# A change to a kernel

A Trainium2 kernel in Tile. Each change is traced through the code before it is run; then its result is given, and at the end why.

## The inputs

From the reference program:

~~~python
D_MODEL = 1024
BATCH = 1
SEQ = 1024
DEPTH = 1
DEC_BATCH = 8
DEC_SEQ = 16
PAST_LEN = 512
CHUNK = 64
EPS = 1e-6
A_CHUNK = 128
A_GROUPS = 8
A_WIDTH = D_MODEL
A_GDIM = A_WIDTH // A_GROUPS
B_HEADS = 4
B_DK = 256
B_DV = 512
B_QK = B_HEADS * B_DK
B_V = B_HEADS * B_DV
ROPE_BASE = 10000.0
SPLITS = (A_WIDTH, 2 * A_WIDTH, 2 * A_WIDTH + B_QK, 2 * A_WIDTH + 2 * B_QK,
          2 * A_WIDTH + 2 * B_QK + B_V, 2 * A_WIDTH + 2 * B_QK + 2 * B_V)
IN_COLS = 2 * A_WIDTH + 2 * B_QK + 2 * B_V + 2 * D_MODEL
P_HEADS = 8
P_NKEYS = 128
P_EXPERTS = P_NKEYS * P_NKEYS
P_DKEY = 256
P_HALF = P_DKEY // 2
P_TOPK = 16
P_BLOCK = 256
kernel_name = "hybrid_sgu_retention_peer_stream_step"
_drawn_inputs = setup_inputs
def setup_inputs(seed: int = 0) -> dict:
    key = jax.random.key(seed)
    ks = jax.random.split(key, 21)
    f = jnp.float32
    nrm = lambda k, shape, scale: jax.random.normal(k, shape, f) * scale
    return {
        "x_prompt": nrm(ks[0], (BATCH, SEQ, D_MODEL), 1.0),
        "x_sample": nrm(ks[1], (DEC_BATCH, DEC_SEQ, D_MODEL), 1.0),
        "state_ret": nrm(ks[2], (DEPTH, DEC_BATCH, B_HEADS, B_DK, B_DV), 0.1),
        "w_in": nrm(ks[3], (DEPTH, D_MODEL, IN_COLS), D_MODEL ** -0.5),
        "w_s": nrm(ks[4], (DEPTH, A_GROUPS, A_CHUNK, A_CHUNK), A_CHUNK ** -0.5),
        "b_s": 1.0 + nrm(ks[5], (DEPTH, A_GROUPS, A_CHUNK), 0.02),
        "g_sgu": 1.0 + nrm(ks[6], (DEPTH, A_WIDTH), 0.02),
        "w_proj_a": nrm(ks[7], (DEPTH, A_WIDTH, D_MODEL), A_WIDTH ** -0.5),
        "w_proj_b": nrm(ks[8], (DEPTH, B_V, D_MODEL), B_V ** -0.5),
        "b_gate": nrm(ks[9], (DEPTH, 2 * D_MODEL), 0.01),
        "w_out": nrm(ks[10], (DEPTH, D_MODEL, D_MODEL), D_MODEL ** -0.5),
        "g_mix": 1.0 + nrm(ks[11], (DEPTH, D_MODEL), 0.02),
        "g_ffn": 1.0 + nrm(ks[12], (DEPTH, D_MODEL), 0.02),
        "w_query": nrm(ks[13], (DEPTH, D_MODEL, P_HEADS * P_DKEY), D_MODEL ** -0.5),
        "sub_keys_1": nrm(ks[14], (DEPTH, P_NKEYS, P_HALF), P_HALF ** -0.5),
        "sub_keys_2": nrm(ks[15], (DEPTH, P_NKEYS, P_HALF), P_HALF ** -0.5),
        "expert_u": nrm(ks[16], (DEPTH, P_EXPERTS, D_MODEL), D_MODEL ** -0.5),
        "expert_v": nrm(ks[17], (DEPTH, P_EXPERTS, D_MODEL), D_MODEL ** -0.5),
        "g_final": 1.0 + nrm(ks[18], (D_MODEL,), 0.02),
    }
def setup_inputs(seed=0):
    import zlib
    import numpy as np
    out = dict(_drawn_inputs(seed))
    spreads = {}
    factors = {'b_s': 8.0,
     'g_sgu': 2.759,
     'b_gate': 8.0,
     'g_ffn': 8.0,
     'w_query': 4.169,
     'sub_keys_1': 4.204,
     'sub_keys_2': 4.248,
     'expert_u': 4.605,
     'expert_v': 4.128,
     'g_final': 2.899}
    for name, (base, spread) in spreads.items():
        noise = np.random.default_rng([zlib.crc32(name.encode()), seed]).standard_normal(out[name].shape)
        drawn = base * np.exp(spread * noise) if base else spread * noise
        out[name] = __import__('jax').numpy.asarray(drawn.astype(out[name].dtype))
    for name, factor in factors.items():
        out[name] = (out[name] * factor).astype(out[name].dtype)
    return out
~~~

## The kernel

This version passes the check below. Parts that the changes do not touch are left out, as marked.

~~~python
from contextlib import ExitStack
from itertools import chain
import concourse.bass as bass
import concourse.tile as tile
from concourse import mybir
from concourse._compat import with_exitstack
F32 = mybir.dt.float32
F32R = mybir.dt.float32r
BF16 = mybir.dt.bfloat16
I32 = mybir.dt.int32
U32 = mybir.dt.uint32
AF = mybir.ActivationFunctionType
OP = mybir.AluOpType
AX = mybir.AxisListType
P = 128
D = 1024
KD = D // P
NTILE = 9
HEADS, DK, DV = 4, 256, 512
PH, NKEYS, TOPK = 8, 128, 16
HK = PH * TOPK
NB, LS = 8, 16
PAST = 512
EPS = 1e-6
GAMMA = [1.0 - 2.0 ** (-5.0 - h) for h in range(HEADS)]
U_IN, U_PA, U_PB, U_OUT, U_Q, N_UNITS = 0, 80, 88, 104, 112, 128
C_GMIX, C_GSGU, C_BG, C_GFFN, C_SK1, C_SK2 = 0, 8, 16, 32, 40, 168
N_VEC = 296
K_KDP, K_EPP, K_DMP, K_TRI, K_IOTA, K_ID = 0, 4, 8, 520, 648, 776
N_CST = 904
S_KDS, S_EPS, S_DMS, S_TRS = 0, 32, 36, 548
N_SMP = 676
GROUPS = [[0, 1], [2, 3, 4, 5], [6, 7, 8]]
GATHER, DENSE = [0, 1, 2, 6, 7], [3, 4, 5, 8]
EARLY = [0, 1, 8]
TD = len(DENSE) * P
EC = 4
LT = 16
BE = 8
@with_exitstack
def step_kernel(ctx: ExitStack, tc: tile.TileContext, x, state, wall, wst, bs, rows, vec, cst, smp, cosd, sind, euv,
                eud, evd,
                y_p, y_s, st_p, st_s, sgu_s):
    nc = tc.nc
    const = ctx.enter_context(tc.tile_pool(name="const", bufs=1))
    dr = ctx.enter_context(tc.tile_pool(name="dr", bufs=1, space=bass.MemoryType.DRAM))
    peer = ctx.enter_context(tc.tile_pool(name="peer", bufs=1))
    act = ctx.enter_context(tc.tile_pool(name="act", bufs=1))
    trunk_sb, trunk_ps = ExitStack(), ExitStack()
    wp = trunk_sb.enter_context(tc.tile_pool(name="wp", bufs=2))
    gp = trunk_ps.enter_context(tc.tile_pool(name="gp", bufs=2, space=bass.MemoryType.PSUM))
    sp = trunk_ps.enter_context(tc.tile_pool(name="sp", bufs=4, space=bass.MemoryType.PSUM))
    mm, tr = nc.tensor.matmul, nc.tensor.transpose
    cs = const.tile([P, N_CST], F32, name="cs")
    nc.sync.dma_start(cs, cst)
    vc = const.tile([P, N_VEC], F32, name="vc")
    nc.sync.dma_start(vc, vec)
    ident = cs[:, K_ID:K_ID + P]
    sk = [vc[:, C_SK1:C_SK1 + P], vc[:, C_SK2:C_SK2 + P]]
    hb = const.tile([P, 16], F32, name="hb")
    nc.vector.tensor_scalar(hb, vc[:, C_BG:C_BG + 16], 0.5, None, op0=OP.mult)
    epst = const.tile([P, 1], F32, name="epst")
    nc.vector.memset(epst, EPS)
    xsp, tsp, ssp = [], [], []
    for i in range(NTILE):
        xsp.append(dr.tile([P, D], F32, name=f"xsp{i}"))
        tsp.append(dr.tile([P, D], F32, name=f"tsp{i}"))
        ssp.append(dr.tile([P, PH, 2 * P], F32, name=f"ssp{i}"))
    pdr = dr.tile([NKEYS // BE, P, TD // LT, BE * LT], F32, name="pdr")
    iota = const.tile([P, TOPK], BF16, name="iota")
    nc.scalar.mul(iota, cs[:, K_IOTA:K_IOTA + TOPK], -1.0)
    stsp = [dr.tile([P, 2, DV], F32, name=f"stsp{h}") for h in range(HEADS)]
    order = []
    for g in range(len(GROUPS)):
        for h in range(HEADS):
            for b in (8 + h, 12 + h, 16 + 2 * h, 17 + 2 * h, 24 + 2 * h, 25 + 2 * h):
# ... lines 77 to 85 left out
        order += [U_OUT + i for i in range(8)] + [U_Q + i for i in range(16)]
    per = len(order) // len(GROUPS)
    NRAW, NPART, NBK = 3, 4, 2
    GB = 4
    MIX = 3
    wst_ = {"take": 0, "load": 0, "split": 0}
    raws, parts = {}, {}
    n_raw = lambda n: 2 * GB + MIX if n < per - 2 else NRAW
    pair = None
    def load(n):
        nonlocal pair
        if n < per - 2 and n % 3 < 2:
            if n % 3 == 0:
                pair = peer.tile([P, 2, 4, 256], F32, name="gat", bufs=GB)
            t = pair[:, n % 3]
        else:
            t = wp.tile([P, 4, 256], F32, name="wraw", bufs=NRAW)
        nc.sync.dma_start(t, wall[order[n]])
        return t
    def take():
        n = wst_["take"]
        wst_["take"] += 1
        while wst_["split"] < min(n + 3, len(order)):
            s = wst_["split"]
            while wst_["load"] < min(s + n_raw(wst_["load"]), len(order)):
                l = wst_["load"]
                raws[l] = load(l)
                wst_["load"] += 1
            hi, lo = (wp.tile([P, 4, 256], F32R, name=n, bufs=NPART) for n in ("whi", "wlo"))
# ... lines 115 to 118 left out
    def products(w, a):
        return [(w[0], a[0]), (w[1], a[0]), (w[0], a[1])]
    late = []
    def store(out, src, after=2):
        late.append([after, out, src])
    def flush(all_=False):
        for e in late:
            e[0] -= 1
        while late and (all_ or late[0][0] <= 0):
            _, out, src = late.pop(0)
            nc.sync.dma_start(out, src)
    def mm_us(n):
        return n / 2400.0
    def col(t, k, T):
        return t[k // 2][:, k % 2, :T] if isinstance(t, list) else t[:, k, :T]
    def gemm_f(acts, T, base, nk=2):
        ps = gp.tile([P, 2, 512], F32, name="gps")
        for kh in range(nk):
            u, w = take()
            assert u == base + kh, (u, base, kh)
            for c in range(2):
                for k in range(4):
                    pr = products([t[:, k, c * P:(c + 1) * P] for t in w], [col(t, kh * 4 + k, T) for t in acts])
                    for j, (x, y) in enumerate(pr):
                        mm(ps[:, c, :T], x, y, start=kh == 0 and k == 0 and j == 0,
                           stop=kh == nk - 1 and k == 3 and j == len(pr) - 1)
            yield 8 * len(pr) * mm_us(T)
        return ps[:, :, :T]
    def gemm_t(acts, nt, base):
        ps = gp.tile([P, 4, 256], F32, name="gps")
        for kh in range(2):
            u, w = take()
            assert u == base + kh, (u, base, kh)
            for i in range(nt):
                last = i % 2 == 1 or i == nt - 1
                for k in range(4):
                    pr = products([t[:, k] for t in w], [t[:, kh * 4 + k, i * P:(i + 1) * P] for t in acts])
                    for j, (x, y) in enumerate(pr):
                        mm(ps[:, i], y, x, start=kh == 0 and k == 0 and j == 0 and i % 2 == 0,
                           stop=kh == 1 and k == 3 and j == len(pr) - 1 and last)
            yield 4 * nt * len(pr) * mm_us(256)
        return ps[:, :nt]
    def split(parts, src, scale=None):
        if scale is None:
            nc.scalar.copy(parts[0], src)
        else:
            nc.scalar.activation(parts[0], src, AF.Copy, scale=scale)
        if scale is None:
            nc.vector.tensor_tensor(parts[1], src, parts[0].bitcast(F32), op=OP.subtract)
        else:
            nc.vector.scalar_tensor_tensor(parts[1], src, scale, parts[0].bitcast(F32), op0=OP.mult, op1=OP.subtract)
    def sumsq(src, dst):
        junk = gp.tile([P, D], F32, name="gps")
        nc.scalar.activation(junk, src, AF.Square, accum_out=dst)
    def rstd_of(r, ssq, n, bias):
        nc.scalar.activation(r, ssq, AF.Sqrt, scale=1.0 / n, bias=bias)
        nc.vector.reciprocal(r, r)
    def pair_tiles(pool, T, tag, k=KD):
        return [pool.tile([P, k, T], F32R, name=f"{tag}{j}", tag=f"{tag}{j}") for j in range(2)]
    hTs = {}
    def front(gi, pl):
        tl = GROUPS[gi]
        nt = len(tl)
        xt = pl.tile([P, nt, D], F32, name="xt")
        ss = pl.tile([P, 4], F32, name="fss")
        junk = pl.tile([P, D], BF16, name="fjunk")
        for i, t in enumerate(tl):
            nc.sync.dma_start(xt[:, i], x[t])
        yield
        for i in range(nt):
            nc.scalar.activation(junk, xt[:, i], AF.Square, accum_out=ss[:, i:i + 1])
            rstd_of(ss[:, i:i + 1], ss[:, i:i + 1], D, epst)
            nc.scalar.activation(xt[:, i], xt[:, i], AF.Copy, scale=ss[:, i:i + 1])
            if i % 2:
                yield
        hT = hTs[gi] = pair_tiles(act, nt * P, "h")
        for k in range(KD):
            ps = sp.tile([P, 512], F32, name="sps")
            for i in range(nt):
                tr(ps[:, i * P:(i + 1) * P], xt[:, i, k * P:(k + 1) * P], ident)
            split([t[:, k] for t in hT], ps[:, :nt * P], vc[:, C_GMIX + k:C_GMIX + k + 1])
            if k % 2:
                yield
    def trunk(gi):
        tl = GROUPS[gi]
        nt = len(tl)
        T = nt * P
        sample = tl[0] == 0
        if gi == 0:
            with tc.tile_pool(name="p0", bufs=1) as pl:
                for _ in front(0, pl):
                    pass
        hT = hTs[gi]
        with tc.tile_pool(name="pm", bufs=1) as pm:
            pb = pm.tile([P, KD, T], F32, name="pb")
            with tc.tile_pool(name="p1", bufs=1) as pl:
                yield from retention(pl, tl, nt, T, sample, hT, pb)
            with tc.tile_pool(name="p2", bufs=1) as pl:
                mT = yield from gating(pl, tl, nt, T, sample, hT, pb)
        with tc.tile_pool(name="p3", bufs=1) as py:
            tT = pair_tiles(py, T, "y")
            rs = py.tile([P, 4], F32, name="rs")
            with tc.tile_pool(name="p4", bufs=1) as pl:
                unit = yield from project(pl, tl, nt, T, mT, tT, rs)
                flush(True)
            with tc.tile_pool(name="p5", bufs=1) as pl:
                yield from query(gi, pl, tl, nt, T, tT, rs, unit)
                flush(True)
    NSB, SBA = 10, 4
    def retention(pl, tl, nt, T, sample, hT, pb):
        cosT = pl.tile([P, T], F32, name="cosT")
        sinT = pl.tile([P, T], F32, name="sinT")
        nc.sync.dma_start(cosT, cosd[:, tl[0] * P:tl[0] * P + T])
        nc.sync.dma_start(sinT, sind[:, tl[0] * P:tl[0] * P + T])
        cos2 = cosT[:, None, :].to_broadcast([P, 2, T])
        sin2 = sinT[:, None, :].to_broadcast([P, 2, T])
        if sample:
            cm = pl.tile([P, S_TRS], F32, name="cm")
            nc.sync.dma_start(cm, smp[:, :S_TRS])
            Sbs = {}
            def load_state(n):
                for m in range(n if n > SBA - 1 else 0, min(n + 1, HEADS * NB * 2)):
                    Sbs[m] = pl.tile([P, DV], F32, name="Sb", bufs=NSB)
                    j, c = divmod(m, 2)
                    nc.sync.dma_start(Sbs[m], state[j % NB, j // NB, c * P:(c + 1) * P])
            load_state(SBA - 1)
            qm = pl.tile([P, 2, NB, 2 * LS], F32, name="qm")
            nc.vector.memset(qm, 0.0)
        def rotary(ps, name):
            a = pl.tile([P, 2, T], F32, name=name)
            b = pl.tile([P, 2, T], F32, name="rot", tag="sg")
            nc.vector.tensor_tensor(a, ps, cos2, op=OP.mult)
            nc.vector.tensor_tensor(b, ps, sin2, op=OP.mult)
            nc.vector.tensor_tensor(a[:, 0], a[:, 0], b[:, 1], op=OP.subtract)
            nc.vector.tensor_tensor(a[:, 1], a[:, 1], b[:, 0], op=OP.add)
            return a
        def finish(o):
            ybT = pair_tiles(pl, T, "y", 4)
            for i in range(nt):
                ps = sp.tile([P, 4, P], F32, name="sps")
                for k in range(4):
                    tr(ps[:, k], o[:, i, k * P:(k + 1) * P], ident)
                split([t[:, :, i * P:(i + 1) * P] for t in ybT], ps)
            return ybT
        def merge_b(ybT, h, o=None):
            for cb in range(4):
                dst = pb[:, 2 * cb:2 * cb + 2]
                if h == HEADS - 1:
                    th = pl.tile([P, 2, T], F32, name="th", tag="sg")
                    ps = yield from gemm_f(hT, T, U_IN + 2 * (36 + cb))
                    for c in range(2):
                        j = 8 + 2 * cb + c
                        nc.scalar.activation(th[:, c], ps[:, c], AF.Tanh, scale=0.5, bias=hb[:, j:j + 1])
                ybT = ybT or finish(o)
                ps = yield from gemm_f(ybT, T, U_PB + 4 * cb + h, 1)
                if h == 0:
                    nc.scalar.copy(dst, ps)
                else:
                    nc.vector.tensor_tensor(dst, ps, dst, op=OP.add)
                if h == HEADS - 1:
                    nc.vector.scalar_tensor_tensor(dst, th, 1.0, dst, op0=OP.add, op1=OP.mult)
        pend = None
        for h in range(HEADS):
            ps = yield from gemm_f(hT, T, U_IN + 2 * (8 + h))
            if h:
                ybT = finish(pend)
            q = rotary(ps, "q")
            kk = rotary((yield from gemm_f(hT, T, U_IN + 2 * (12 + h))), "kk")
            v = pl.tile([P, nt, DV], F32, name="v")
            for j in range(2):
                ps = yield from gemm_t(hT, nt, U_IN + 2 * (16 + 2 * h + j))
                nc.scalar.copy(v[:, :, j * 256:(j + 1) * 256], ps)
            scs, kts = {}, {}
            def score(i):
# ... lines 293 to 295 left out
                sc = scs[i] = pl.tile([P, P], F32, name="sc", bufs=2)
                kt = kts[i] = pl.tile([P, 256], F32, name="kt", bufs=2)
                ps = sp.tile([P, 512], F32, name="sps")
                for c in range(2):
                    mm(ps[:, :P], kk[:, c, cols], q[:, c, cols], start=c == 0, stop=c == 1)
                for c in range(2):
                    tr(ps[:, P * (1 + c):P * (2 + c)], kk[:, c, cols], ident)
                dm, m0 = (cm, S_DMS + h * P) if tl[i] == 0 else (cs, K_DMP + h * P)
                nc.vector.tensor_tensor(sc, ps[:, :P], dm[:, m0:m0 + P], op=OP.mult)
                if tl[i] == 0:
                    nc.scalar.copy(kt, ps[:, P:3 * P])
                    for c in range(2):
                        qv = q[:, c, cols].rearrange("p (b a l) -> p b a l", a=2, l=LS)
                        dv = qm[:, c].rearrange("p (b a) m -> p b a m", a=2)
                        for a in range(2):
                            nc.vector.tensor_copy(dv[:, :, a, a * LS:(a + 1) * LS], qv[:, :, a])
                else:
                    nc.scalar.activation(kt, ps[:, P:3 * P], AF.Copy, scale=cs[:, K_KDP + h:K_KDP + h + 1])
            score(0)
            yield 0.6
            ss = pl.tile([P, 4], F32, name="ss", bufs=2)
            S = None
            if tl[0] > 1:
                S = pl.tile([P, 2, DV], F32, name="S")
                nc.sync.dma_start(S, stsp[h])
            for i, t in enumerate(tl):
                score(i + 1)
                sc, kt = scs.pop(i), kts.pop(i)
                cols = slice(i * P, (i + 1) * P)
                po = sp.tile([P, DV], F32, name="sps")
                if t == 0:
                    mm(po, sc, v[:, i], start=True, stop=False)
                    vs = [pl.tile([P, DV], F32R, name=f"vs{j}") for j in range(2)]
                    split(vs, v[:, i])
                    for b in range(NB):
                        c0 = S_KDS + h * NB + b
                        for c in range(2):
                            load_state(2 * (h * NB + b) + c + SBA)
                            Sb = Sbs.pop(2 * (h * NB + b) + c)
                            kb = [pl.tile([P, P], F32R, name=f"kb{j}", bufs=2) for j in range(2)]
                            split(kb, kt[:, c * P:(c + 1) * P], cm[:, c0:c0 + 1])
                            pu = sp.tile([P, DV], F32, name="sps")
                            for j, (x, y) in enumerate(products(kb, vs)):
                                mm(pu, x, y, start=j == 0, stop=j == 2)
                            r = 2 * LS * (b // 2)
                            mm(po[r:r + 2 * LS], qm[:, c, b], Sb, start=False, stop=b % 2 == 1 and c == 1)
                            nc.vector.scalar_tensor_tensor(Sb, Sb, GAMMA[h] ** LS, pu, op0=OP.mult, op1=OP.add)
                            nc.gpsimd.dma_start(st_s[b, h, c * P:(c + 1) * P], Sb)
                        yield 3.5
                else:
                    mm(po, sc, v[:, i], start=True, stop=S is None)
                    pus = []
                    for c in range(2):
                        pu = sp.tile([P, DV], F32, name="sps")
                        mm(pu, kt[:, c * P:(c + 1) * P], v[:, i], start=True, stop=True)
                        pus.append(pu)
                    if S is not None:
                        for c in range(2):
                            mm(po, q[:, c, cols], S[:, c], start=False, stop=c == 1)
# ... lines 355 to 357 left out
                    else:
                        S = pl.tile([P, 2, DV], F32, name="S")
# ... lines 360 to 363 left out
                nc.scalar.activation(po, po, AF.Square, accum_out=ss[:, i:i + 1])
            if tl[-1] == NTILE - 1:
                store(st_p[h].rearrange("(c p) v -> p c v", p=P), S)
            elif S is not None:
                store(stsp[h], S)
            rr = pl.tile([P, 4], F32, name="rr", bufs=2)
            n0 = int(sample)
            if sample:
                rstd_of(rr[:, :1], ss[:, :1], DV, cm[:, S_EPS + h:S_EPS + h + 1])
            rstd_of(rr[:, n0:nt], ss[:, n0:nt], DV, cs[:, K_EPP + h:K_EPP + h + 1])
            for j in range(2):
                ps = yield from gemm_t(hT, nt, U_IN + 2 * (24 + 2 * h + j))
                sg = pl.tile([P, nt, 256], F32, name="sg", tag="sg")
                nc.scalar.activation(sg, ps, AF.Silu)
# ... lines 378 to 381 left out
            if h:
                yield from merge_b(ybT, h - 1)
        yield from merge_b(None, HEADS - 1, pend)
    def gating(pl, tl, nt, T, sample, hT, pb):
        va = []
        ylo = pl.tile([P, KD, T], F32R, name="ylo")
        segs = ([(0, 1, LS)] if sample else []) + [(int(sample), nt, P)]
        wsb = {}
        if sample:
            trs = pl.tile([P, P], F32, name="trs")
            nc.sync.dma_start(trs, smp[:, S_TRS:S_TRS + P])
            w16 = pl.tile([P, 8, LS], F32, name="w16")
            for n in range(NB):
                nc.sync.dma_start(w16[n * LS:(n + 1) * LS], wst[:, :LS, :LS].rearrange("g m n -> m g n"))
        def prefetch_ws(g):
            if g < 8:
                bsb = pl.tile([P, P], F32, name="bsb", bufs=2)
                nc.sync.dma_start(bsb, row_bcast(bs, slice(g, g + 1)))
                w = [pl.tile([P, P], F32, name=f"ws{n}", bufs=2) for n in range(len(segs))]
                nc.sync.dma_start(w[-1], wst[g])
                nc.vector.tensor_tensor(w[-1], w[-1], cs[:, K_TRI:K_TRI + P], op=OP.mult)
                if sample:
                    r16 = lambda a: a.rearrange("p (b l) -> p b l", l=LS)
                    nc.vector.tensor_tensor(r16(w[0]), r16(trs), w16[:, g, None, :].to_broadcast([P, NB, LS]),
                                            op=OP.mult)
                wsb[g] = w, bsb
        sb = pl.tile([P, nt, 4], F32, name="sb")
        junk = pl.tile([P, 2, P], BF16, name="gjunk")
        for b in range(4):
            ps = yield from gemm_t(hT, nt, U_IN + 2 * (4 + b))
            va.append(pl.tile([P, 2, nt, P], F32, name=f"va{b}", tag=f"vy{b}"))
# ... lines 413 to 417 left out
        ss = pl.tile([P, 4], F32, name="ss")
# ... lines 419 to 423 left out
        if sample:
            for j in range(2):
                cols = slice(j * 512, (j + 1) * 512)
                grow = pl.tile([P, 4, P], F32, name="grow", bufs=2)
# ... lines 428 to 433 left out
        for b in range(4):
            ups = yield from gemm_f(hT, T, U_IN + 2 * b)
            mix, taps = [], []
            for c in range(2):
                taps.append(wsb.pop(2 * b + c))
                prefetch_ws(2 * b + c + 1)
                mix.append(sp.tile([P, 512], F32, name="sps"))
# ... lines 441 to 443 left out
            yhi.append(pl.tile([P, 2, T], F32R, name=f"yhi{b}", tag=f"vy{b}"))
            for c in range(2):
                g = 2 * b + c
                uT = pl.tile([P, T], F32, name="uT", bufs=2)
                nc.scalar.activation(uT, ups[:, c], AF.Gelu_apprx_tanh)
                yt = pl.tile([P, T], F32, name="yt")
                bsb = taps[c][1]
                for i0, i1, n in segs:
                    r3 = lambda a: a[:, i0 * P:i1 * P].rearrange("p (c n) -> p c n", n=n)
                    nc.vector.scalar_tensor_tensor(r3(yt), r3(mix[c]), vc[:, C_GSGU + g:C_GSGU + g + 1],
                                                   bsb[:, None, :n].to_broadcast([P, (i1 - i0) * P // n, n]),
                                                   op0=OP.mult, op1=OP.add)
                nc.vector.tensor_tensor(uT, yt, uT, op=OP.mult)
                split((yhi[b][:, c], ylo[:, g]), uT)
                yield 0.22 * nt
        for cb in range(4):
            ps = yield from gemm_f(hT, T, U_IN + 2 * (32 + cb))
            th = []
            for c in range(2):
                j = 2 * cb + c
                th.append(pl.tile([P, T], F32, name="th", tag="uT", bufs=2))
                nc.scalar.activation(th[c], ps[:, c], AF.Tanh, scale=0.5, bias=hb[:, j:j + 1])
            if cb == 3:
                mT = pair_tiles(act, T, "h")
                for k in range(6):
                    split([t[:, k] for t in mT], pb[:, k], 0.5)
            ps = yield from gemm_f((yhi, ylo), T, U_PA + 2 * cb)
            for c in range(2):
                k = 2 * cb + c
                nc.vector.scalar_tensor_tensor(th[c], th[c], 1.0, ps[:, c], op0=OP.add, op1=OP.mult)
                nc.vector.tensor_tensor(pb[:, k], pb[:, k], th[c], op=OP.add)
                if cb == 3:
                    split([t[:, k] for t in mT], pb[:, k], 0.5)
        return mT
    def project(pl, tl, nt, T, mT, tT, rs):
        grow = pl.tile([P, D], F32, name="grow")
        nc.sync.dma_start(grow, row_bcast(rows, 1))
        x1 = pl.tile([P, nt, D], F32, name="x1")
        junk = pl.tile([P, 256], BF16, name="pjunk")
        ss = pl.tile([P, nt, 4], F32, name="ss")
        for i, t in enumerate(tl):
            nc.sync.dma_start(x1[:, i], x[t])
        def turn(b):
            for k in (2 * b, 2 * b + 1):
                ps = sp.tile([P, 512], F32, name="sps")
                for i in range(nt):
                    tr(ps[:, i * P:(i + 1) * P], x1[:, i, k * P:(k + 1) * P], ident)
                split([t[:, k] for t in tT], ps[:, :T], vc[:, C_GFFN + k:C_GFFN + k + 1])
        def squares(b):
            for i in range(nt):
                nc.scalar.activation(junk, x1[:, i, b * 256:(b + 1) * 256], AF.Square, accum_out=ss[:, i, b:b + 1])
        for b in range(4):
            unit = gemm_t(mT, nt, U_OUT + 2 * b)
            yield next(unit)
            if b:
                turn(b - 1)
                squares(b - 1)
            ps = yield from unit
            xs = x1[:, :, b * 256:(b + 1) * 256]
            nc.vector.tensor_tensor(xs, xs, ps, op=OP.add)
        unit = gemm_f(tT, T, U_Q)
        yield next(unit)
        turn(3)
# ... lines 507 to 509 left out
        for i, t in enumerate(tl):
            store(xsp[t], x1[:, i], 1)
            tt = pl.tile([P, D], F32, name="tt", bufs=2)
            nc.vector.scalar_tensor_tensor(tt, x1[:, i], rs[:, i:i + 1], grow, op0=OP.mult, op1=OP.mult)
            store(tsp[t], tt, 1)
            if i == 1:
                flush(True)
        return unit
    def query(gi, pl, tl, nt, T, tT, rs, unit):
        def scores(h, qh):
            for i, t in enumerate(tl):
                ps = sp.tile([P, 2, P], F32, name="sps")
                for c in range(2):
                    mm(ps[:, c], qh[:, c, i * P:(i + 1) * P], sk[c], start=True, stop=True)
                st = pl.tile([P, 2, P], F32, name="st", bufs=2 * nt)
                nc.scalar.activation(st, ps, AF.Copy, scale=rs[:, i:i + 1])
                st = st.rearrange("p a b -> p (a b)")
                if t in EARLY:
                    top_keys(t, h, st)
                else:
                    store(ssp[t][:, h], st, 1)
        prev = None
        ahead = front(gi + 1, pl) if gi + 1 < len(GROUPS) else iter(())
        next(ahead, None)
        for h in range(PH):
            qh = pl.tile([P, 2, T], F32, name="qh", bufs=2)
            unit = unit or gemm_f(tT, T, U_Q + 2 * h)
            nc.scalar.copy(qh, (yield from unit))
            unit = None
            if prev:
                scores(*prev)
            if h > 1:
                next(ahead, None)
            prev = (h, qh)
            yield 0.5 * nt
        scores(*prev)
        yield 0.5 * nt
        for _ in ahead:
            pass
    AHEAD, LAG = 2, 1
    PACE = [5.0]
    BOOST = [100]
    AB = 2
    EUB, RWB = 3, 4
    AA = (1, 3)
    BB = (1, 0)
    EXC = 4
    DP = 200
    ready = set()
    T_ = {}
    def top16(src, tmp, v, ix):
        nc.vector.max(v[:, :8], src)
        nc.vector.max_index(ix[:, :8], v[:, :8], src)
        nc.vector.match_replace(tmp, v[:, :8], src, -3.0e38)
        nc.vector.max(v[:, 8:], tmp)
        nc.vector.max_index(ix[:, 8:], v[:, 8:], tmp)
    early, keyed = {}, {}
    def top_keys(t, h, src):
        if t not in early:
            early[t] = (peer.tile([P, 2, PH, TOPK], F32, name="v12", bufs=2),
                        peer.tile([P, 2, PH, TOPK], BF16, name="i12", bufs=2))
        v12, i12 = early[t]
        tmp = peer.tile([P, P], F32, name="ktmp")
        iu = peer.tile([P, 2, TOPK], U32, name="iu")
        for c in range(2):
            top16(src[:, c * P:(c + 1) * P], tmp, v12[:, c, h], iu[:, c])
        nc.vector.tensor_copy(i12[:, :, h], iu)
        keyed[t] = h + 1
    def topk_units(kind, t):
        d = T_[t] = {}
        if kind == "g":
            d["idx"] = peer.tile([P, HK], I32, name="idx", bufs=2)
            d["s"] = peer.tile([P, HK], F32, name="sdot", bufs=2)
        d["w"] = peer.tile([P, HK], F32, name="w" + kind, bufs=2 if kind == "g" else 1)
        sc = {}
        def load_s(h):
            if h < PH:
                sc[h] = peer.tile([P, 2 * P], F32, name="s12", bufs=2)
                nc.sync.dma_start(sc[h], ssp[t][:, h])
        if t not in early:
            load_s(0)
            load_s(1)
            for h in range(PH):
                top_keys(t, h, sc[h])
                load_s(h + 2)
                yield 2.5
        v12, i12 = early.pop(t)
        cand = peer.tile([P, PH, 64], F32, name="cand", tag="oh")
        lo = 0
        for i0, i1, nj in ((0, 1, 16), (1, 4, 8), (4, 8, 4), (8, 16, 1)):
            ni = i1 - i0
            nc.vector.tensor_tensor(cand[:, :, lo:lo + ni * nj].rearrange("p h (i j) -> p h i j", j=nj),
                                    v12[:, 0, :, i0:i1, None].to_broadcast([P, PH, ni, nj]),
                                    v12[:, 1, :, None, :nj].to_broadcast([P, PH, ni, nj]), op=OP.add)
            lo += ni * nj
        vals = peer.tile([P, PH, TOPK], F32, name="vals")
        pos = peer.tile([P, PH, TOPK], U32, name="pos")
        for h in range(PH):
            tmp = peer.tile([P, P], F32, name="ktmp")
# ... lines 609 to 613 left out
        pf = peer.tile([P, HK], F32, name="pf", tag="ktmp")
        fi = peer.tile([P, HK], F32, name="fi", tag="s12", bufs=2)
        sh = peer.tile([P, HK], U32, name="sh")
        ij = peer.tile([P, 2, HK], BF16, name="ij", tag="pos")
# ... lines 618 to 626 left out
        m = peer.tile([P, HK], F32, name="m", tag="sh")
# ... lines 628 to 631 left out
        e = d["e"] = peer.tile([P, 2, HK], F32, name="e12")
        for c in range(2):
            for q in range(2):
                n, hh = HK // 2, PH // 2
                hs = slice(q * n, (q + 1) * n)
                oh = peer.tile([P, n, TOPK], BF16, name="oh")
# ... lines 638 to 642 left out
                yield 2.5
        if kind == "g":
            stt(m, e[:, 0], float(NKEYS), e[:, 1], op0=OP.mult, op1=OP.add)
            nc.vector.tensor_copy(d["idx"], m)
        w3 = d["w"].rearrange("p (h k) -> p h k", k=TOPK)
        sm = peer.tile([P, PH], F32, name="sm")
# ... lines 649 to 655 left out
    def dots(t, j, b):
        d = T_[t]
        nc.vector.tensor_tensor_reduce(out=b[:, :D], in0=b[:, :D], in1=d["x"], op0=OP.mult, op1=OP.add,
                                       scale=1.0, scalar=0.0, accum_out=d["s"][:, j:j + 1])
        nc.scalar.activation(d["s"][:, j:j + 1], d["s"][:, j:j + 1], AF.Gelu_apprx_tanh)
        nc.scalar.activation(d["s"][:, j:j + 1], d["s"][:, j:j + 1], AF.Copy, scale=d["w"][:, j:j + 1])
    def gathered():
        if len(queue) > AHEAD and queue[AHEAD] is not None:
            dots(*queue[AHEAD])
        if len(queue) > AHEAD + LAG:
            last = queue.pop()
            if last is not None:
                t, j, b = last
                d = T_[t]
                nc.vector.scalar_tensor_tensor(d["acc"], b[:, D:], d["s"][:, j:j + 1], d["acc"], op0=OP.mult, op1=OP.add)
                if j == HK - 1:
                    out_norm(d["acc"], peer.tile([P, 2 * D], F32, name="gat", bufs=GB), t)
                    del T_[t]
    def gather(t):
        d = T_[t]
        d["x"] = peer.tile([P, D], F32, name="tx")
        nc.sync.dma_start(d["x"], tsp[t])
        d["acc"] = peer.tile([P, D], F32, name="acc", bufs=2)
        nc.sync.dma_start(d["acc"], xsp[t])
        for j in range(HK):
            b = peer.tile([P, 2 * D], F32, name="gat", bufs=GB)
            nc.gpsimd.indirect_dma_start(out=b, out_offset=None, in_=euv,
                                         in_offset=bass.IndirectOffsetOnAxis(ap=d["idx"][:, j:j + 1], axis=0))
            queue.insert(0, (t, j, b))
            gathered()
            yield PACE[0]
    def expand(t):
        d = T_.pop(t)
        ps = sp.tile([P, 3, P], F32, name="sps")
        tr(ps[:, 0], d["e"][:, 0], ident)
        tr(ps[:, 1], d["e"][:, 1], ident)
        tr(ps[:, 2], d["w"], ident)
        eT = peer.tile([P, 4, P], F32, name="eT", tag="oh")
        nc.scalar.mul(eT[:, :2], ps[:, :2], -1.0)
        nc.scalar.copy(eT[:, 2], ps[:, 2])
        nc.scalar.mul(eT[:, 3], ps[:, 2], -1.0)
        io = cs[:, K_IOTA:K_IOTA + P]
        st = None
        def products(c, ab):
            nonlocal st
            r = c % (LT // EC)
            if r == 0:
                st = ex.tile([P, NKEYS, LT], F32, name="st")
            ps = sp.tile([P, EC, P], F32, name="sps")
            for j in range(EC):
                mm(ps[:, j], ab[:, 0, j], ab[:, 1, j], start=True, stop=True)
            nc.scalar.copy(st[:, :, EC * r:EC * (r + 1)].rearrange("p e t -> p t e"), ps)
            if r == LT // EC - 1:
                nc.gpsimd.dma_start(pdr[:, :, DENSE.index(t) * (P // LT) + c * EC // LT].rearrange("b p f -> p b f"),
                                    st.rearrange("p (b e) t -> p b (e t)", e=BE))
        last = None
        for c in range(P // EC):
            ab = ex.tile([P, 2, EC, P], F32, name="ab", bufs=AB)
            if c % BB[0] >= BB[1]:
                nc.vector.tensor_tensor(ab[:, 1], eT[:, 1, EC * c:EC * c + EC, None].to_broadcast([P, EC, P]),
                                        io[:, None, :].to_broadcast([P, EC, P]), op=OP.is_equal)
            else:
                for j in range(EC):
                    k = EC * c + j
                    nc.scalar.activation(ab[:, 1, j], io, AF.Square, scale=-1.0, bias=eT[:, 1, k:k + 1])
                nc.scalar.activation(ab[:, 1], ab[:, 1], AF.Relu, scale=-1.0, bias=1.0)
            for j in range(EC):
                k = EC * c + j
                if j % 4 in AA:
                    nc.vector.tensor_scalar(ab[:, 0, j], io, eT[:, 0, k:k + 1], eT[:, 2, k:k + 1],
                                            op0=OP.is_equal, op1=OP.mult)
                else:
                    nc.scalar.activation(ab[:, 0, j], io, AF.Square, scale=-1.0, bias=eT[:, 0, k:k + 1])
                    nc.scalar.activation(ab[:, 0, j], ab[:, 0, j], AF.Relu, scale=eT[:, 3, k:k + 1],
                                         bias=eT[:, 2, k:k + 1])
            if last:
                products(*last)
            last = c, ab
            yield EXC
        products(*last)
    def out_norm(acc, tmp, t):
        nc.sync.dma_start(tmp[:, D:], row_bcast(rows, 2))
        final_norm(acc, tmp[:, :D], tmp[:, D:], t)
    def final_norm(acc, junk, g, t):
        r = peer.tile([P, 1], F32, name="rfin", bufs=2)
        nc.scalar.activation(junk, acc, AF.Square, accum_out=r)
        rstd_of(r, r, D, epst)
        nc.vector.scalar_tensor_tensor(acc, acc, r, g, op0=OP.mult, op1=OP.mult)
        nc.sync.dma_start(y_s if t == 0 else y_p[t - 1], acc)
    expanded, staged = set(), set()
    def prepare():
        left, wait = list(GATHER), list(DENSE)
        while left or wait:
            due = next((t for t in wait if t in ready), None)
            free = left and left[0] in ready and len([1 for d in T_.values() if "idx" in d]) < 2
            late = due is not None and due in GROUPS[-1]
            if free and not late and (due is None or not staged):
                yield from topk_units("g", left[0])
                staged.add(left.pop(0))
            elif due is not None:
                for c in chain(topk_units("p", due), expand(due)):
                    yield c if not late else c / 2
                wait.remove(due)
                expanded.add(due)
            else:
                yield None
    def gather_all():
        for t in GATHER:
            while t not in staged:
                if any(queue):
                    queue.insert(0, None)
                    gathered()
                yield None
            staged.remove(t)
            yield from gather(t)
        for _ in range(AHEAD + LAG + 1):
            queue.insert(0, None)
            gathered()
            yield PACE[0]
    prep = prepare()
    lanes = [[0.0, gather_all()], [0.0, prep]]
    tm = 0.0
    def run_side(limit):
        while lanes:
            lane = min(lanes, key=lambda l: l[0])
            if lane[0] >= limit:
                return
            try:
                if len(ready) == NTILE and lane[1] is prep:
                    with tc.high_priority(BOOST[0]):
                        c = next(lane[1])
                else:
                    c = next(lane[1])
                lane[0] = limit if c is None else lane[0] + c
            except StopIteration:
                lanes.remove(lane)
    def advance(c):
        nonlocal tm
        tm += c
        flush()
        run_side(tm)
    ex_sb = ExitStack()
    for gi in range(len(GROUPS)):
        if gi == len(GROUPS) - 1:
            ex = ex_sb.enter_context(tc.tile_pool(name="ex", bufs=1))
        for c in trunk(gi):
            advance(c)
        ready.update(GROUPS[gi])
    prep = ExitStack()
    dx = prep.enter_context(tc.tile_pool(name="dx", bufs=2))
    tT = pair_tiles(act, TD, "h")
    for n, t in enumerate(DENSE):
        xt = dx.tile([P, D], F32, name="dx")
        nc.sync.dma_start(xt, tsp[t])
        for j in range(2):
            ps = sp.tile([P, 4, P], F32, name="sps")
            for k in range(4):
                tr(ps[:, k], xt[:, (4 * j + k) * P:(4 * j + k + 1) * P], ident)
            split([w[:, 4 * j:4 * j + 4, n * P:(n + 1) * P] for w in tT], ps)
    while len(expanded) < len(DENSE):
        tm += 1.0
        run_side(tm)
    prep.close()
    ex_sb.close()
    trunk_sb.close()
    trunk_ps.close()
    dq = ctx.enter_context(tc.tile_pool(name="dq", bufs=1))
    dense_sb = ExitStack()
    wp = dense_sb.enter_context(tc.tile_pool(name="dw", bufs=1))
    dp = dense_sb.enter_context(tc.tile_pool(name="dp", bufs=1))
    dps = ctx.enter_context(tc.tile_pool(name="dps", bufs=1, space=bass.MemoryType.PSUM))
    outs = [(n, j) for j in range(2) for n in range(len(DENSE))]
    held, blocked = outs[:6], outs[6:]
    res = {o: dps.tile([P, 512], F32, name=f"res{o[0]}{o[1]}") for o in held}
    oacc = {o: dq.tile([P, 512], F32, name=f"oacc{o[0]}{o[1]}") for o in blocked}
    eu, ev, G, raw = {}, {}, {}, {}
    pt = None
    def fetch(name, e):
        if e < NKEYS:
            raw[name, e] = wp.tile([P, D], F32, name="wraw", bufs=RWB)
            nc.sync.dma_start(raw[name, e], eud[e].rearrange("p k e -> p (k e)") if name == "eu" else evd[e])
    def split_u(e):
        if e < NKEYS:
            eu[e] = [wp.tile([P, D], F32R, name=n, bufs=EUB) for n in ("whi", "wlo")]
            split(eu[e], raw.pop(("eu", e)))
    def split_v(e):
        r = raw.pop(("ev", e))
        ev[e] = []
        for j in range(2):
            h = [dp.tile([P, 512], F32R, name=f"ev{j}{m}", bufs=(2, NBK + 1)[j]) for m in range(2)]
            split(h, r[:, 512 * j:512 * j + 512])
            ev[e].append(h)
    def value(ps, o, e, start, stop):
        n, j = o
        g, w = [p[:, n * P:(n + 1) * P] for p in G[e]], ev[e][j]
        pr = [(g[0], w[0]), (g[0], w[1]), (g[1], w[0])]
        for i, (x, y) in enumerate(pr):
            mm(ps, x, y, start=start and i == 0, stop=stop and i == 2)
    def block(o, es):
        ps = dps.tile([P, 512], F32, name="blk")
        for e in es:
            value(ps, o, e, e == es[0], e == es[-1])
        if es[0] == 0:
            nc.vector.tensor_copy(oacc[o], ps)
        else:
            nc.vector.tensor_tensor(oacc[o], oacc[o], ps, op=OP.add)
    us = 24 * mm_us(TD)
    todo = []
    hp = ExitStack()
    hp.enter_context(tc.high_priority(DP))
    for e in range(2):
        fetch("eu", e)
        split_u(e)
    fetch("ev", 0)
    for e in range(NKEYS + 1):
        if e < NKEYS:
            if e % BE == 0:
                pt = dp.tile([P, TD // LT, BE, LT], F32, name="pt", bufs=2)
                nc.sync.dma_start(pt.rearrange("p c e t -> p c (e t)"), pdr[e // BE])
            ps = dps.tile([P, TD], F32, name="S")
            for k in range(KD):
                w, a = [p[:, k * P:(k + 1) * P] for p in eu[e]], [p[:, k] for p in tT]
                for i, (x, y) in enumerate(((w[0], a[0]), (w[1], a[0]), (w[0], a[1]))):
                    mm(ps, x, y, start=k == 0 and i == 0, stop=k == KD - 1 and i == 2)
            del eu[e]
            split_v(e)
# ... lines 882 to 884 left out
            a = dp.tile([P, TD], F32, name="a", bufs=2)
# ... lines 886 to 888 left out
            G[e] = [dp.tile([P, TD], F32R, name=f"g{m}", bufs=NBK + 1) for m in range(2)]
            split(G[e], a)
            hp.close()
            advance(us)
            hp.enter_context(tc.high_priority(DP))
        if todo:
            block(*todo.pop())
        if e:
            for o in held:
# ... lines 898 to 911 left out
    dz = ctx.enter_context(tc.tile_pool(name="dz", bufs=len(DENSE)))
    grow = dz.tile([P, D], F32, name="grow", bufs=1)
    xts = [dz.tile([P, D], F32, name="dx") for _ in DENSE]
# ... lines 915 to 918 left out
    for n, t in enumerate(DENSE):
# ... lines 920 to 922 left out
        final_norm(xts[n], dz.tile([P, D], F32, name="djunk", bufs=2), grow, t)
# ... lines 924 to 926 left out
def row_bcast(a, r, cols=None):
    v = a[r] if cols is None else a[r, cols]
    return bass.AP(tensor=v.tensor, offset=v.offset, ap=[[0, P]] + [list(p) for p in v.ap])
# ... lines 930 to 953 left out
def units(w):
    r, c = w.shape
    return w.reshape(r // 512, 4, P, c // 256, 256).transpose(3, 0, 2, 1, 4).reshape(-1, P, 4, 256)
_OUTS = [((8, P, D), "float32"), ((P, D), "float32"), ((HEADS, DK, DV), "float32"),
         ((NB, HEADS, DK, DV), "float32"), ((P, D), "float32")]
_SHAPES = [(1, 1024, D), (NB, LS, D), (1, 1, HEADS, DK, DV), (1, NB, HEADS, DK, DV), (1, NB, LS, D)]
def kernel(**inputs):
# ... lines 961 to 964 left out
    cst, smp, cosd, sind = constants()
# ... lines 966 to 982 left out
    for name, v in ins.items():
        v = np.ascontiguousarray(v)
        arrays[f"in_{name}_dram"] = v
        args.append(nc.dram_tensor(f"in_{name}_dram", v.shape, mybir.dt.from_np(v.dtype), kind="ExternalInput").ap())
    for i, (shape, dtype) in enumerate(_OUTS):
        dt = mybir.dt.from_np(np.dtype(dtype))
        args.append(nc.dram_tensor(f"out_{i}_dram", shape, dt, kind="ExternalOutput").ap())
# ... lines 990 to 994 left out
~~~

## The check

Each version is built for the chip and then run in the instruction-level simulator with its race detector on. The run must end, and the outputs must be finite and agree with the reference within bounds. A version can fail by a data race, a semaphore race, a deadlock, NaN or inf, wrong values, a read of memory that it has not written, or a refusal by the build. The simulator fills memory that was never written with NaN and refuses most reads of bytes that still belong to an earlier tile. Tile gives a tile its slot at its first write; tiles of one tag take their slots in the order in which the code first writes them, while other ready work may be reordered; a deadlock over slots is found when the kernel is built. The race detector takes semaphore waits and drains, with what follows from them, as order. Queue order serves between TensorE's matmuls and transposes, except in the row-tile case below; on another engine it does not order a compute instruction's write after an earlier compute instruction's read, whatever the distance. It also counts as data races, when nothing orders them, two engines on one PSUM bank and 32-partition quadrant, reads included; two matmuls from different row tiles of one tiling mode into one bank and quadrant; and two Pool instructions in which different Q7 cores both read or both write the same 16 partitions, the cores being counted from each operand's start partition. A wait on an engine's compute instruction covers its earlier compute instructions. Most reads of SBUF or PSUM bytes last written under another tensor's name are refused, padding included.

## Change 1, to the kernel above

~~~diff
--- before.py
+++ after.py
@@ -31,8 +31,8 @@
 S_KDS, S_EPS, S_DMS, S_TRS = 0, 32, 36, 548
 N_SMP = 676
 GROUPS = [[0, 1], [2, 3, 4, 5], [6, 7, 8]]
-GATHER, DENSE = [0, 1, 2, 6, 7], [3, 4, 5, 8]
-EARLY = [0, 1, 8]
+GATHER, DENSE = [0, 1, 6, 7, 8], [2, 3, 4, 5]
+EARLY = [0, 1, 6, 7]
 TD = len(DENSE) * P
 EC = 4
 LT = 16
@@ -199,6 +199,17 @@
             split([t[:, k] for t in hT], ps[:, :nt * P], vc[:, C_GMIX + k:C_GMIX + k + 1])
             if k % 2:
                 yield
+    def turn_dense(pl):
+        tT = hTs["dense"] = pair_tiles(act, TD, "h")
+        for n, t in enumerate(DENSE):
+            xt = pl.tile([P, D], F32, name="dx", bufs=2)
+            nc.sync.dma_start(xt, tsp[t])
+            yield
+            for j in range(2):
+                ps = sp.tile([P, 4, P], F32, name="sps")
+                for k in range(4):
+                    tr(ps[:, k], xt[:, (4 * j + k) * P:(4 * j + k + 1) * P], ident)
+                split([w[:, 4 * j:4 * j + 4, n * P:(n + 1) * P] for w in tT], ps)
     def trunk(gi):
         tl = GROUPS[gi]
         nt = len(tl)
@@ -228,8 +239,9 @@
     def retention(pl, tl, nt, T, sample, hT, pb):
         cosT = pl.tile([P, T], F32, name="cosT")
         sinT = pl.tile([P, T], F32, name="sinT")
-        nc.sync.dma_start(cosT, cosd[:, tl[0] * P:tl[0] * P + T])
-        nc.sync.dma_start(sinT, sind[:, tl[0] * P:tl[0] * P + T])
+        for i0, i1 in ([(0, 1)] if sample else []) + [(int(sample), nt)]:
+            for w, d in ((cosT, cosd), (sinT, sind)):
+                nc.sync.dma_start(w[:, i0 * P:i1 * P], d[:, tl[i0] * P:(tl[i0] + i1 - i0) * P])
         cos2 = cosT[:, None, :].to_broadcast([P, 2, T])
         sin2 = sinT[:, None, :].to_broadcast([P, 2, T])
         if sample:
@@ -315,7 +327,7 @@
             yield 0.6
             ss = pl.tile([P, 4], F32, name="ss", bufs=2)
             S = None
-            if tl[0] > 1:
+            if tl[-1] > nt:
                 S = pl.tile([P, 2, DV], F32, name="S")
                 nc.sync.dma_start(S, stsp[h])
             for i, t in enumerate(tl):
@@ -529,7 +541,7 @@
                 else:
                     store(ssp[t][:, h], st, 1)
         prev = None
-        ahead = front(gi + 1, pl) if gi + 1 < len(GROUPS) else iter(())
+        ahead = front(gi + 1, pl) if gi + 1 < len(GROUPS) else turn_dense(pl)
         next(ahead, None)
         for h in range(PH):
             qh = pl.tile([P, 2, T], F32, name="qh", bufs=2)
@@ -580,7 +592,9 @@
         if kind == "g":
             d["idx"] = peer.tile([P, HK], I32, name="idx", bufs=2)
             d["s"] = peer.tile([P, HK], F32, name="sdot", bufs=2)
-        d["w"] = peer.tile([P, HK], F32, name="w" + kind, bufs=2 if kind == "g" else 1)
+            d["w"] = peer.tile([P, HK], F32, name="w", bufs=2)
+        else:
+            d["w"] = peer.tile([P, HK], F32, name="wp")
         sc = {}
         def load_s(h):
             if h < PH:
@@ -747,14 +761,13 @@
         left, wait = list(GATHER), list(DENSE)
         while left or wait:
             due = next((t for t in wait if t in ready), None)
-            free = left and left[0] in ready and len([1 for d in T_.values() if "idx" in d]) < 2
+            free = left and left[0] in ready and len([1 for d in T_.values() if "s" in d]) < 2
             late = due is not None and due in GROUPS[-1]
             if free and not late and (due is None or not staged):
                 yield from topk_units("g", left[0])
                 staged.add(left.pop(0))
             elif due is not None:
-                for c in chain(topk_units("p", due), expand(due)):
-                    yield c if not late else c / 2
+                yield from chain(topk_units("p", due), expand(due))
                 wait.remove(due)
                 expanded.add(due)
             else:
@@ -801,21 +814,10 @@
         for c in trunk(gi):
             advance(c)
         ready.update(GROUPS[gi])
-    prep = ExitStack()
-    dx = prep.enter_context(tc.tile_pool(name="dx", bufs=2))
-    tT = pair_tiles(act, TD, "h")
-    for n, t in enumerate(DENSE):
-        xt = dx.tile([P, D], F32, name="dx")
-        nc.sync.dma_start(xt, tsp[t])
-        for j in range(2):
-            ps = sp.tile([P, 4, P], F32, name="sps")
-            for k in range(4):
-                tr(ps[:, k], xt[:, (4 * j + k) * P:(4 * j + k + 1) * P], ident)
-            split([w[:, 4 * j:4 * j + 4, n * P:(n + 1) * P] for w in tT], ps)
+    tT = hTs.pop("dense")
     while len(expanded) < len(DENSE):
         tm += 1.0
         run_side(tm)
-    prep.close()
     ex_sb.close()
     trunk_sb.close()
     trunk_ps.close()
~~~

### Trace

1. Hunks, in order.
- Lists: `GATHER` becomes [0,1,6,7,8], `DENSE` [2,3,4,5], `EARLY` [0,1,6,7].
- `turn_dense`: tags h0/h1 in `act`, `dx` (two slots), `sps`; reads `tsp`.
- `retention`: cos/sin loads are split, and the `S` test becomes `tl[-1] > nt`.
- `query`: `ahead` in the last group is `turn_dense(pl)`.
- `topk_units`: tag `wg` becomes `w`, `wp` stays.
- `prepare`: counts `"s"` instead of `"idx"`; the halved pace for late tiles goes.
- Tail: the turning block and the rebinding of `prep` go; `tT` is popped from `hTs`.

2. Cos/sin. Group 0 has segments (0,1) and (1,2): columns 0:128 from `tl[0]*P` = 0, and 128:256 from `tl[1]*P` = 128. Group 1 loads 512 columns from 256; group 2 loads 384 from 768. Every byte of both tiles is written, from the same sources as before.

3. `tl[-1] > nt`: group 0 gives 1 > 2, false; group 1 gives 5 > 4, true; group 2 gives 8 > 3, true. `tl[0] > 1` gave the same answers, so `stsp` is read only after group 0 stored it.

4. Does `turn_dense` read `tsp` before it is written, or take the h slots too soon? `tsp[2..5]` is stored in group 1's `project`, and `flush(True)` follows it, so the stores precede the loads in the code. The h slots were held by group 2's `mT`, last read by `gemm_t(mT, ...)` in `project`, which is traced before `query`. The new first write is the `split` after the second `next(ahead)`, at h = 2. Shape is [128, 8, 512], as group 1's `hT` already is under these tags. Of the six calls at h = 2..7 the first four resume it, one for each dense tile, and `for _ in ahead` finds nothing left. The write-and-read order closes this one.

5. New `dx` space: 2 x 4 KiB in p5 of group 2. In group 1, p5 held `front`'s 12 KiB `xt` with larger qh and st; py shrinks from T = 512 to 384. `ex` is open only in group 2, but larger phases pass there. Growth is small.

6. Names. `d["s"]` exists exactly where `d["idx"]` does. `w` (two slots) and `wp` (one) equal the old counts. `prep` now stays the generator, so `lane[1] is prep` also holds in the dense phase; that changes priority only, and `hp.close()` precedes `advance(us)`. `expand` needs `sp` and `ex`, and the while loop completes four expansions before either closes.

7. Who holds the `v12` and `i12` slots (`bufs=2`)? They are written in `top_keys`, both by `query` for EARLY tiles and by `topk_units` for the others. Group 0's `query` writes 0 and 1; both are popped by prep during trunk(1). In trunk(2), prep works through dense 2, 3, 4, 5, each taking one slot. At `scores(0, ...)` in query(2), tiles 6 and 7 each take one, next to each other in code, and keep them until `topk_units("g", 6)` and `("g", 7)`. Those need `left[0] in ready`, true only after trunk(2). Formerly one tile, 8, held a slot across this stretch, leaving the other for the rest. The question is whether a dense tile starts after 6 and 7 but before `ready` contains 6.

8. Clock of trunk(2), T = 384. One unit is 24 x 0.16 = 3.84 for both gemm forms. Units before U_Q: 112. `scores(0, ...)` is called in the h = 1 trip, after units 112..115, so after 116 units = 445.4. Printed extras: 4 x 0.6, 8 x 0.66 and 1.5, together 9.2. Mark: 454.6 + x, with x the yields in lines left out of `retention`, `gating` and `project`. The trunk's end is 12 units (46) and about seven yields of 1.5 later: about 511 + x.

9. Clock of prep. Its lane stood at the limit when trunk(1) ended, so dense 2 starts at 0. One dense tile costs 8 x 2.5 = 20 for heads, 4 x 2.5 = 10 in the one-hot loop, and 32 x `EXC` 4 = 128 in `expand`: 158 + y, y being unseen yields in `topk_units`. Dense 3 starts at 158 + y, 4 at 316 + 2y, 5 at 474 + 3y. Tile 5 starts inside the interval when 474 + 3y lies between 454.6 + x and 511 + x. With no unseen yields it does, at 474. Since x and y are in left-out lines, the margin of 19 at one end and 37 at the other is not proved. With y of 10 for eight top-16 calls and x near 18, 504 lies between 473 and 529, still inside.

10. What if 5 starts outside? Before the mark, the `v12` order is 4, 5, 6, 7: each waits only for a tile whose readers need no later slot. After trunk(2), `prepare` sees 6 ready. Gather 0 takes 128 x 5 = 640 of trunk(1)'s 655 or more, so gather 1 has removed itself from `staged`; `not staged` holds and 6 goes before 5, freeing a slot. Both ends are safe; only the interval matters.

11. Inside it: order of first writes for `v12` is ..., 3, 4, 6, 7, 5. Tiles 6 and 7 take the slots of 3 and 4 when those are read out. Tile 5 needs 6 or 7 released. Tile 6's release needs `topk_units("g", 6)` to read it, which first writes `cand` (tag `oh`, one slot) in code after 5's `cand`. Tile 5's `cand` reads `v12[5]`, which has no slot. Also `ktmp` has one slot: 6's later heads take it in code after 5's head 0. May the scheduler move gather 6 ahead? No: tiles of one tag are first written in code order, so `oh` and `ktmp` pin it. The cycle is closed.

12. Tile 8, no longer early: `ssp[8]` is stored in query(2), `flush(True)` follows, and its `v12` comes after 6 and 7 are popped. `y_p[t - 1]` gets 7 from `final_norm` in the gather path. Tiles 2..5 index `pdr` by `DENSE.index`, 0..3, and `tT` columns agree.

13. Weighing: values, reads and order in the other hunks close. The one fault is two early tiles sitting on both `v12` slots while dense tile 5 is prepared. Printed yields put 5's start at 474 against a mark of 455 and an end of 511, with unseen yields leaving some doubt. The forecast is a slot deadlock found at the build; failing that, a pass.

Verdict before the run: it deadlocks (chance of passing: 27 in 100).

### Result

The version deadlocked.

~~~text
DeadlockException: Deadlock detected!
Tile s12_21747 (needed by I-21748, InstDMACopy from kernel.py::602) is waiting for a slot of tag 's12' (without tag= or offset=, a tile's tag is its name) of pool 'peer' (bufs=2); all of that tag's slots are held by s12_21630, s12_21653.
Tile v12_21681 (needed by I-21685, InstMax from kernel.py::573) is waiting for a slot of tag 'v12' (without tag= or offset=, a tile's tag is its name) of pool 'peer' (bufs=2); all of that tag's slots are held by v12_21570, v12_21661.
Tile tx_29246 (needed by I-29247, InstDMACopy from kernel.py::691) is waiting for a slot of tag 'tx' (without tag= or offset=, a tile's tag is its name) of pool 'peer' (bufs=1); all of that tag's slots are held by tx_23507.
Tile acc_35122 (needed by I-35123, InstDMACopy from kernel.py::693) is waiting for a slot of tag 'acc' (without tag= or offset=, a tile's tag is its name) of pool 'peer' (bufs=2); all of that tag's slots are held by acc_23509, acc_29248.
Tile st_22222 (needed by I-22223, InstActivation from kernel.py::537) is waiting for a slot of tag 'st' (without tag= or offset=, a tile's tag is its name) of pool 'p5' (bufs=6); all of that tag's slots are held by st_21679, st_21829, st_21847, st_22035, st_22053, st_22204.
Tile qh_22447 (needed by I-22537, InstTensorCopy from kernel.py::549) is waiting for a slot of tag 'qh' (without tag= or offset=, a tile's tag is its name) of pool 'p5' (bufs=2); all of that tag's slots are held by qh_22102, qh_22271.
Tile wraw_23424 (needed by I-23425, InstDMACopy from kernel.py::838) is waiting for a slot of tag 'wraw' (without tag= or offset=, a tile's tag is its name) of pool 'dw' (bufs=4); all of that tag's slots are held by wraw_23201, wraw_23238, wraw_23322, wraw_23324.
Tile whi_23326 (needed by I-23328, InstTensorCopy from kernel.py::163) is waiting for a slot of tag 'whi' (without tag= or offset=, a tile's tag is its name) of pool 'dw' (bufs=3); all of that tag's slots are held by whi_23191, whi_23197, whi_23242.
[cut]
~~~

## Trying a fix

Steps 7 and 11 name the crowding of `v12`, but the message shows another order. `v12_21681` directly follows `st_21679`, which fits tile 7 in `scores`; `v12_21661` is then tile 6, and `v12_21570` a dense tile, likely 5, begun before the mark and caught between heads, where step 10 called it safe. Its next heads come in code after tile 7's `top_keys`. `ktmp` has one slot, filled in code order, and tile 7's `match_replace` into it needs `v12_21681`. So the dense tile never finishes, and `s12_21747` waits too. The message is cut. The `EARLY` line sets it off: two late early tiles plus one dense tile need three slots. A repair can bound this at two or add slots. A third slot costs 1.5 KiB in `peer`, open in every phase; one late early tile, as before, costs nothing.

~~~diff
--- before.py
+++ after.py
@@ -33,5 +33,5 @@
 GROUPS = [[0, 1], [2, 3, 4, 5], [6, 7, 8]]
 GATHER, DENSE = [0, 1, 6, 7, 8], [2, 3, 4, 5]
-EARLY = [0, 1, 6, 7]
+EARLY = [0, 1, 6]
 TD = len(DENSE) * P
 EC = 4
~~~

`prepare` holds at most one unpopped tile of its own, and only tile 6 now sits beside it, so two slots serve wherever the dense tile starts. Tile 7 goes through `ssp[7]`, stored in `query` and flushed there; its keys are taken after tile 6 is popped. No space is added by the patch. Risks left are the change's own: `dx` in `p5`, the new place of `turn_dense`, and any fault that the deadlock hid. Chance of passing: 85 in 100.

The patched version passed the check.

The pass confirms that the crowding is gone once tile 7 leaves `EARLY`; it does not show which dense tile was caught, since "likely 5" rests on yields in left-out lines. The patched version was not run on a chip. The patch cures the fault for the check and gives up tile 7's early keys, which now go through `ssp[7]`. A third slot for both `v12` and `i12` is untested.

## Why change 1 failed

The deciding rule is that tiles of one tag are first written in code order, so a tile refused its slot also holds back every later user of the tags that it needs next. It comes from the check's slot statement. The starting kernel was protected because only tile 8 was early in the last group, beside the one tile that `prepare` works on at a time; tiles 0 and 1 fill both slots while `ready` is empty.

On a chip. The build stops while the instructions are being ordered, so no program exists and nothing reaches a chip.

The trace in hindsight. Step 7 decided it: two early tiles against two `v12` slots while a dense tile is prepared. Its closing question is too narrow, since it leaves out a dense tile that starts before 6 and 7 and is still between heads.

Step 10's "each waits only for a tile whose readers need no later slot" fails for such a tile, which still needs `ktmp` and `iu` after tile 7 in the code; "Both ends are safe; only the interval matters" falls with it. Step 11's order, "..., 3, 4, 6, 7, 5", and its "`v12[5]`, which has no slot" do not describe this run, and step 13 repeats them. The forecast of a slot deadlock was right, by a neighbouring cycle.

Steps 8 and 9 rested on left-out yields, and "still inside" was a guess. The dense tile, likely 5, began before the mark, by less than the 20 units of its head loop, which is printed in full. The patched version agrees with the count in step 7: with one late early tile, two slots are enough.

To carry over. When a change adds a tile that keeps a slot across other work, count the slots held together at that point, including by a user that is only halfway. Then check whether that user's remaining steps need a tag that the newcomer takes earlier in the code.
